# A change to a kernel

A Trainium2 kernel in Tile for eight cores. Each change is traced through the code before it is run; then its result is given, and at the end why.

## The inputs

From the reference program:

~~~python
D_MODEL = 2048
BATCH = 1
SEQ = 256
DEPTH = 1
HEAD_DIM = 128
N_HEADS_A = 8
N_HEADS_B = 8
D_A = N_HEADS_A * HEAD_DIM
D_B = N_HEADS_B * HEAD_DIM
D_MIX = D_A + D_B
IDX_HEADS = 16
IDX_DIM = 64
DSA_TOPK_MAX = 256
MOBA_BLOCK = 256
MOBA_TOPK_MAX = 3
DSA_Q_CHUNK = 64
MOBA_Q_CHUNK = 16
RMS_EPS = 1e-6
NEG_INF = -1e30
COL_WIDTHS = [D_A, D_A, D_A, D_A,
              IDX_HEADS * IDX_DIM, IDX_DIM, IDX_HEADS,
              D_B, D_B, D_B, D_B]
D_IN = sum(COL_WIDTHS)
COL_SPLITS = [int(s) for s in np.cumsum(COL_WIDTHS)[:-1]]
kernel_name = "hybrid_dsa_moba_adaln_block"
_drawn_inputs = setup_float32
def setup_float32(seed: int = 0) -> dict:
    key = jax.random.key(0)
    ks = jax.random.split(key, 12)
    nrm = jax.random.normal
    x = nrm(ks[0], (BATCH, SEQ, D_MODEL), jnp.float32)
    c = nrm(ks[1], (BATCH, D_MODEL), jnp.float32)
    w_ada = nrm(ks[2], (DEPTH, D_MODEL, 3 * D_MODEL), jnp.float32) * (0.5 * D_MODEL ** -0.5)
    b_ada = 0.01 * nrm(ks[3], (DEPTH, 3 * D_MODEL), jnp.float32)
    g_norm = 1.0 + 0.02 * nrm(ks[4], (DEPTH, D_MODEL), jnp.float32)
    w_in = nrm(ks[5], (DEPTH, D_MODEL, D_IN), jnp.float32) * D_MODEL ** -0.5
    q_norm_a = 1.0 + 0.02 * nrm(ks[6], (DEPTH, HEAD_DIM), jnp.float32)
    k_norm_a = 1.0 + 0.02 * nrm(ks[7], (DEPTH, HEAD_DIM), jnp.float32)
    k_norm_idx = 1.0 + 0.02 * nrm(ks[8], (DEPTH, IDX_DIM), jnp.float32)
    q_norm_b = 1.0 + 0.02 * nrm(ks[9], (DEPTH, HEAD_DIM), jnp.float32)
    k_norm_b = 1.0 + 0.02 * nrm(ks[10], (DEPTH, HEAD_DIM), jnp.float32)
    w_out = nrm(ks[11], (DEPTH, D_MIX, D_MODEL), jnp.float32) * D_MIX ** -0.5
    return {"x": x, "c": c, "w_ada": w_ada, "b_ada": b_ada, "g_norm": g_norm, "w_in": w_in,
            "q_norm_a": q_norm_a, "k_norm_a": k_norm_a, "k_norm_idx": k_norm_idx,
            "q_norm_b": q_norm_b, "k_norm_b": k_norm_b, "w_out": w_out}
def setup_float32(seed=0):
    import zlib
    import numpy as np
    out = dict(_drawn_inputs(seed))
    spreads = {}
    factors = {'b_ada': 7.178,
     'g_norm': 5.366,
     'q_norm_a': 8.0,
     'k_norm_a': 8.0,
     'k_norm_idx': 7.349,
     'q_norm_b': 8.0,
     'k_norm_b': 8.0}
    for name, (base, spread) in spreads.items():
        noise = np.random.default_rng([zlib.crc32(name.encode()), seed]).standard_normal(out[name].shape)
        drawn = base * np.exp(spread * noise) if base else spread * noise
        out[name] = __import__('jax').numpy.asarray(drawn.astype(out[name].dtype))
    for name, factor in factors.items():
        out[name] = (out[name] * factor).astype(out[name].dtype)
    return out
def setup_inputs():
    return {k: jnp.asarray(v).astype(jnp.bfloat16) for k, v in setup_float32(0).items()}
~~~

## The kernel

This version passes the check below.

~~~python
from concourse import mybir
import concourse.bass as bass
import numpy as np
BF = mybir.dt.bfloat16
F32 = mybir.dt.float32
F16 = mybir.dt.float16
AF = mybir.ActivationFunctionType
OP = mybir.AluOpType
AX = mybir.AxisListType
ALL = [list(range(8))]
M8 = ("core_a", "core_b", "hbm")
NEG = -1e30
def input_shard_spec():
    return {
        "x": (None, None, M8),
        "g_norm": (None, M8),
        "w_out": (None, None, M8),
    }
def _tables():
    h = np.arange(16)
    pc = np.zeros((8, 128, 12), np.float32)
    causal = np.zeros((8, 64, 128), np.float32)
    for j in range(8):
        pc[j, :, 0] = -(2.0 ** -(2 * (j % 4) + 1))
        pc[j, :, 1] = -(2.0 ** -(2 * (j % 4) + 2))
        pc[j, :, 2] = float(j < 4)
        pc[j, :, 3] = float(j >= 4)
        pc[j, 64 + h, 4 + (h // 2) % 4] = 1.0
        pc[j, 64 + h, 8 + (h // 8) * 2 + h % 2] = 1.0
        for u in range(2):
            for t in range(2):
                for i in range(16):
                    row = 128 * t + 16 * j + i
                    key = 128 * u + np.arange(128)
                    causal[j, 32 * u + 16 * t + i] = np.where(key <= row, 0.0, NEG)
    return pc, causal
def kernel(tc, ins, outs):
    nc = tc.nc
    out = outs[0]
    pc_np, causal_np = _tables()
    pc_d = nc.inline_tensor(pc_np, name="pct")
    causal_d = nc.inline_tensor(causal_np.astype(mybir.dt.np(BF)), name="causalt")
    SYNC = mybir.DependencyInfo(mybir.DependencyClass.Sync, mybir.DependencyReason.DATA)
    def after(a, b):
        tc.add_manual_dep(a.ins, b.ins.name, SYNC, reason="dma order")
    pid = nc.sync.partition_id()
    pida = nc.scalar.partition_id()
    w_in = ins["w_in"][0].rearrange("(k p) n -> p k n", p=128)
    w_idx = ins["w_in"][0].rearrange("(k t p) n -> p k t n", p=128, t=2)
    w_ada = ins["w_ada"][0].rearrange("(p k) n -> p k n", p=128)
    b_ada = ins["b_ada"]
    from contextlib import ExitStack
    ET = mybir.EngineType
    with ExitStack() as es:
        es.enter_context(tc.manual_schedule(engines={ET.PE, ET.Activation, ET.DVE, ET.SP}))
        sb = es.enter_context(tc.sbuf_pool(name="sb", bufs=1))
        pp = es.enter_context(tc.psum_pool(name="pp", bufs=8))
        def T(shape, dt, name):
            return sb.tile(shape, dt, name=name)
        def P(shape, dt=F32):
            return pp.tile(shape, dt, name="bank", tag="bank")
        def coll(name, dst, src, **kw):
            with tc.collective(replica_groups=ALL, shared_outs=[dst], sems=1, stream=name) as cc:
                inc = cc.remote_dma_broadcast_einops(dst, src, remote_sem=cc.sems[0], **kw)
                cc.wait_inc(cc.sems[0], inc, acquire=[dst])
        nc.scalar.preload_act_table_set("natural_log_exp_and_others")
        eps = T([128, 4], F32, "eps")
        nc.vector.memset(eps[:, 0:1], 1e-6)
        ones_bf = T([128, 512], BF, "ones_bf")
        nc.vector.memset(ones_bf[:], 1.0)
        ident_t = T([128, 128], F32, "ident")
        ident = ident_t[:]
        nc.vector.memset(ident, 1.0)
        nc.gpsimd.affine_select(out=ident, in_=ident, pattern=[[-1, 128]], compare_op=OP.is_equal, fill=0.0, base=0, channel_multiplier=1)
        ones_g = T([128, 128], F32, "ones_g")
        nc.vector.memset(ones_g[:], 1.0)
        rB = T([128, 128], BF, "rB")
        causal = T([128, 128], BF, "causal")
        ksq = T([128, 32], F32, "ksq")
        wl = T([128, 4, 32], F32, "wl")
        selp = T([128, 2, 128], F32, "selp")
        for z in (rB, causal, ksq, wl, selp):
            nc.vector.memset(z[:], 0.0)
        x_sb = T([128, 2, 256], BF, "x_sb")
        nc.scalar.dma_start(out=x_sb[:], in_=ins["x"][0].rearrange("(t p) n -> p t n", p=128))
        c_sb = T([128, 16], BF, "c_sb")
        nc.scalar.dma_start(out=c_sb[:], in_=ins["c"][0].rearrange("(p k) -> p k", p=128))
        ada = T([128, 2, 16, 256], BF, "ada")
        def load_ada(s, k0, k1):
            return nc.sync.dma_start(out=ada[:, s, k0:k1],
                                     in_=w_ada[:, k0:k1, bass.ds(pid * 256 + 2048 * s, 256)])
        load_ada(0, 0, 8)
        load_ada(0, 8, 12)
        ss = T([128, 2], F32, "ss")
        junk = T([128, 2, 256], F32, "junk")
        nc.scalar.activation(out=junk[:, 0], in_=x_sb[:, 0], func=AF.Square, accum_out=ss[:, 0:1])
        ss_op = nc.vector.scalar_tensor_tensor(out=junk[:, 1], in0=x_sb[:, 1], scalar=1.0, in1=x_sb[:, 1], op0=OP.mult, op1=OP.mult, accum_out=ss[:, 1:2])
        ssa = T([128, 8, 2], F32, "ssa")
        coll("X", ssa[:], ss[:], repeat="R p f -> S p R f")
        after(load_ada(0, 12, 16), ss_op)
        load_ada(1, 0, 8)
        pc = T([128, 12], F32, "pc")
        nc.sync.dma_start(out=pc[:], in_=pc_d[bass.ds(pid, 1)].rearrange("o p f -> p (o f)"))
        rA = T([4, 256], BF, "rA")
        nc.sync.dma_start(out=rA[0:3], in_=b_ada[0].rearrange("(s n) -> s n", s=3)[:, bass.ds(pid * 256, 256)])
        nc.sync.dma_start(out=rA[3:4], in_=ins["g_norm"][:, :])
        load_ada(1, 8, 16)
        widx = T([128, 2, 1104], BF, "widx")
        nc.sync.dma_start(out=widx[:], in_=w_idx[:, bass.ds(pid, 1), :, 4096:5200].rearrange("p o t n -> p (o t) n"))
        w4 = T([128, 4, 16, 256], BF, "w4")
        def load_w4(s, hf, k0=0, k1=8):
            k0, k1 = 8 * hf + k0, 8 * hf + k1
            return nc.sync.dma_start(
                out=w4[:, s, k0:k1],
                in_=w_in[:, k0:k1, bass.ds((pid // 4) * 4176 + pid * 256 + 1024 * s, 256)])
        load_w4(0, 0)
        for i, n in enumerate(["q_norm_a", "k_norm_a", "q_norm_b", "k_norm_b"]):
            nc.sync.dma_start(out=rB[i:i + 1], in_=ins[n][:, :])
        nc.sync.dma_start(out=rB[4:5, 0:64], in_=ins["k_norm_idx"][:, :])
        nc.sync.dma_start(out=causal[0:64], in_=causal_d[bass.ds(pid, 1)].rearrange("o p f -> p (o f)"))
        ident_bf = T([128, 128], BF, "ident_bf")
        nc.vector.tensor_copy(out=ident_bf[:], in_=ident)
        ss = T([128, 2], F32, "ss")
        junk = T([128, 256], F32, "junk")
        warm = P([128, 512])
        def heat(n):
            for _ in range(n):
                nc.tensor.matmul(warm[:], lhsT=ones_bf[:, 0:128], rhs=ones_bf[:], start=True, stop=True)
        dist = T([128, 2, 256], BF, "dist")
        nc.gpsimd.iota(dist[:], pattern=[[128, 2], [-1, 256]], base=0, channel_multiplier=1, allow_small_or_imprecise_dtypes=True)
        nc.gpsimd.affine_select(out=dist[:], in_=dist[:], pattern=[[128, 2], [-1, 256]], compare_op=OP.is_ge, fill=1e32, base=0, channel_multiplier=1)
        ce = T([128, 16], F32, "ce")
        nc.scalar.activation(out=ce[:], in_=c_sb[:], func=AF.Exp, scale=-1.0)
        nc.vector.tensor_scalar(out=ce[:], in0=ce[:], scalar1=1.0, scalar2=None, op0=OP.add)
        nc.vector.reciprocal(out=ce[:], in_=ce[:])
        cs = T([128, 16], F32, "cs")
        nc.vector.tensor_tensor(out=cs[:], in0=ce[:], in1=c_sb[:], op=OP.mult)
        chl = T([128, 16, 2], F16, "chl")
        nc.vector.tensor_copy(out=chl[:, :, 0], in_=cs[:])
        nc.vector.tensor_tensor(out=chl[:, :, 1], in0=cs[:], in1=chl[:, :, 0], op=OP.subtract)
        for u in range(2):
            nc.vector.tensor_reduce(out=selp[:, u, 32 * u:32 * u + 32], in_=ident.rearrange("p (b m) -> p m b", b=4), axis=AX.X, op=OP.add)
        aps = P([128, 2, 2, 2])
        def matvec(s, hf):
            for t in range(2):
                for k in range(8 * hf, 8 * hf + 8):
                    nc.tensor.matmul(aps[:, s, t], lhsT=ada[:, s, k, 128 * t:128 * t + 128], rhs=chl[:, k],
                                     start=(s == 0 and t == 0 and k == 0), stop=(k == 15), skip_group_check=True)
        matvec(0, 0)
        matvec(0, 1)
        sst = T([128, 2], F32, "sst")
        nc.vector.tensor_reduce(out=sst[:], in_=ssa[:].rearrange("p r t -> p t r"), axis=AX.X, op=OP.add)
        rstd = T([128, 2], F32, "rstd")
        nc.scalar.activation(out=rstd[:], in_=sst[:], func=AF.Ln, scale=1.0 / 2048, bias=eps[:, 0:1])
        nc.scalar.activation(out=rstd[:], in_=rstd[:], func=AF.Exp, scale=-0.5)
        xn = T([128, 2, 256], F32, "xn")
        for t in range(2):
            nc.vector.tensor_scalar(out=xn[:, t], in0=x_sb[:, t], scalar1=rstd[:, t:t + 1], scalar2=None, op0=OP.mult)
        xT = [P([128, 256]) for _ in range(2)]
        for t in range(2):
            for r in range(2):
                nc.tensor.transpose(xT[t][:, 128 * r:128 * r + 128], xn[:, r, 128 * t:128 * t + 128], ident)
        matvec(1, 0)
        vps = P([128, 2, 4], BF)
        for t in range(2):
            nc.tensor.transpose(vps[:, t], rA[:, 128 * t:128 * t + 128], ident_bf[0:4, 0:4])
        vec = T([128, 2, 4], F32, "vec")
        nc.vector.tensor_copy(out=vec[:], in_=vps[:])
        nc.vector.tensor_scalar(out=vec[:, :, 1], in0=vec[:, :, 1], scalar1=1.0, scalar2=None, op0=OP.add)
        bg1 = T([128, 2], F32, "bg1")
        nc.vector.tensor_tensor(out=bg1[:], in0=vec[:, :, 1], in1=vec[:, :, 3], op=OP.mult)
        shf = T([128, 2], F32, "shf")
        nc.vector.tensor_reduce(out=shf[:], in_=aps[:, 0], axis=AX.X, op=OP.add)
        nc.vector.tensor_tensor(out=shf[:], in0=shf[:], in1=vec[:, :, 0], op=OP.add)
        sident = T([128, 3, 128], BF, "sident")
        for i in range(3):
            nc.vector.tensor_scalar(out=sident[:, i], in0=ident, scalar1=pc[:, i:i + 1], scalar2=None, op0=OP.mult)
        heat(2)
        matvec(1, 1)
        heat(3)
        gsc = T([128, 2], F32, "gsc")
        nc.vector.tensor_reduce(out=gsc[:], in_=aps[:, 1], axis=AX.X, op=OP.add)
        for t in range(2):
            nc.vector.tensor_scalar(out=gsc[:, t:t + 1], in0=gsc[:, t:t + 1], scalar1=vec[:, t, 3:4], scalar2=bg1[:, t:t + 1], op0=OP.mult, op1=OP.add)
        hi = T([128, 2, 256], F16, "hi")
        lo = T([128, 2, 256], F16, "lo")
        h32 = T([128, 2, 256], F32, "h32")
        nc.scalar.activation(out=hi[:, 0], in_=xT[0][:], func=AF.Identity, scale=gsc[:, 0:1], bias=shf[:, 0:1])
        nc.vector.tensor_scalar(out=hi[:, 1], in0=xT[1][:], scalar1=gsc[:, 1:2], scalar2=shf[:, 1:2], op0=OP.mult, op1=OP.add)
        nc.scalar.activation(out=h32[:, 0], in_=xT[0][:], func=AF.Identity, scale=gsc[:, 0:1], bias=shf[:, 0:1])
        nc.vector.tensor_scalar(out=h32[:, 1], in0=xT[1][:], scalar1=gsc[:, 1:2], scalar2=shf[:, 1:2], op0=OP.mult, op1=OP.add)
        hT = T([128, 8, 2, 256], F16, "hT")
        coll("H", hT[:].rearrange("p r t n -> p r (t n)"), hi[:].rearrange("p t n -> p (t n)"), repeat="R p f -> S p R f")
        for t in range(2):
            nc.vector.tensor_tensor(out=lo[:, t], in0=h32[:, t], in1=hi[:, t], op=OP.subtract)
        def part(ps, lw, passes=(0, 1)):
            for i in passes:
                for t in range(2):
                    nc.tensor.matmul(ps, lhsT=lw(t), rhs=(hi, lo)[i][:, t], start=(i == 0 and t == 0), stop=(i == 1 and t == 1))
        def spread(eng, dst, ps):
            o = dst.rearrange("p s (t i) -> p t s i", t=2)
            i_ = ps.rearrange("p (t s i) -> p t s i", t=2, s=8)
            if eng == 0:
                return nc.vector.tensor_copy(out=o, in_=i_)
            return nc.scalar.copy(out=o, in_=i_)
        sk = T([80, 8, 32], F32, "sk")
        kps = P([80, 256])
        klw = lambda t: widx[:, t, 1024:1104]
        qps = {(0, b): P([128, 256]) for b in range(2)}
        qlw = lambda g, b: lambda t: widx[:, t, 512 * g + 128 * b:512 * g + 128 * b + 128]
        part(kps[:], klw, (0,))
        for b in range(2):
            part(qps[0, b][:], qlw(0, b), (0,))
        part(kps[:], klw, (1,))
        spread(0, sk[:], kps[:])
        rk = T([80, 8, 32], F32, "rk")
        coll("K", rk[:], sk[:], rearrange="R p S f -> S p R f")
        rq, sqs = [], []
        for g in range(2):
            sqs.append(T([128, 8, 4, 32], F32, f"sq{g}"))
            rq.append(T([128, 8, 4, 32], F32, f"rq{g}"))
        def q_part(g, b):
            if (g, b) in qps:
                part(qps[g, b][:], qlw(g, b), (1,))
            else:
                qps[g, b] = P([128, 256])
                part(qps[g, b][:], qlw(g, b))
            return spread(1 - b % 2, sqs[g][:, :, b], qps[g, b][:])
        def q_send(g):
            coll(f"Q{g}", rq[g][:].rearrange("p r a b -> p r (a b)"), sqs[g][:].rearrange("p s a b -> p s (a b)"), rearrange="R p S f -> S p R f")
        for b in range(4):
            q0_evac = q_part(0, b)
        q_send(0)
        after(load_w4(0, 1, 0, 4), q0_evac)
        for b in range(3):
            q_part(1, b)
        kw = T([80, 32], F32, "kw")
        nc.vector.tensor_reduce(out=kw[:], in_=rk[:].rearrange("p r b -> p b r"), axis=AX.X, op=OP.add)
        nc.vector.tensor_tensor(out=ksq[0:64], in0=kw[0:64], in1=kw[0:64], op=OP.mult)
        nc.vector.tensor_tensor(out=wl[64:80], in0=kw[64:80].unsqueeze(1).broadcast_to([16, 4, 32]), in1=pc[64:80, 4:8].unsqueeze(2).broadcast_to([16, 4, 32]), op=OP.mult)
        q_evac = q_part(1, 3)
        q_send(1)
        def proj(s, ps, k0, k1, hs=(0, 1)):
            for h in hs:
                for k in range(k0, k1):
                    nc.tensor.matmul(ps[:, h], lhsT=w4[:, s, k, 128 * h:128 * h + 128], rhs=hT[:, k // 2, k % 2],
                                     start=(k == 0 and h == 0), stop=(k == 15), skip_group_check=True)
        def qk_stats(s, ps):
            sq = T([128, 2, 256], BF, f"psq{s}")
            nc.scalar.activation(out=sq[:], in_=ps[:], func=AF.Square)
            raw = T([128, 2, 256], F32, f"raw{s}")
            if s == 0:
                nc.scalar.mul(raw[:], ps[:], gqk[:])
            else:
                nc.scalar.copy(out=raw[:], in_=ps[:])
            return sq, raw
        def qk_norm(s, sq, raw):
            ssp = P([128, 2, 256])
            nc.tensor.matmul(ssp[:], lhsT=ones_bf[:, 0:128], rhs=sq[:], start=True, stop=True)
            r = T([128, 2, 256], F32, f"pr{s}")
            nc.scalar.activation(out=r[:], in_=ssp[:], func=AF.Ln, scale=1.0 / 128, bias=eps[:, 0:1])
            nc.scalar.activation(out=r[:], in_=r[:], func=AF.Exp, scale=-0.5)
            o = T([128, 2, 256], F16, f"qkT{s}")
            nc.gpsimd.tensor_tensor(out=o[:], in0=raw[:], in1=r[:], op=OP.mult)
            return o
        qproj = P([128, 2, 256])
        kproj = P([128, 2, 256])
        proj(0, qproj, 0, 3, (0,))
        kss = P([128, 32])
        nc.tensor.matmul(kss[:], lhsT=ones_g[:], rhs=ksq[:], start=True, stop=True)
        wvp = P([128, 4])
        nc.tensor.matmul(wvp[:], lhsT=wl[:].rearrange("p b r -> p (b r)"), rhs=pc[:, 8:12], start=True, stop=True)
        nps = P([128, 5])
        nc.tensor.matmul(nps[:], lhsT=rB[:], rhs=ident_bf[:, 0:5], start=True, stop=True)
        nv = T([128, 5], F32, "nv")
        nc.vector.tensor_copy(out=nv[:], in_=nps[:])
        gsel = T([128, 2], F32, "gsel")
        nc.vector.tensor_scalar(out=gsel[:], in0=nv[:, 0:2], scalar1=pc[:, 2:3], scalar2=None, op0=OP.mult)
        gsel2 = T([128, 2], F32, "gsel2")
        nc.vector.scalar_tensor_tensor(out=gsel2[:], in0=nv[:, 2:4], scalar=pc[:, 3:4], in1=gsel[:], op0=OP.mult, op1=OP.add)
        gqk = T([128, 1], F32, "gqk")
        nc.vector.scalar_tensor_tensor(out=gqk[:], in0=gsel2[:, 0:1], scalar=128.0 ** -0.5, in1=gsel2[:, 1:2], op0=OP.mult, op1=OP.mult)
        proj(0, qproj, 3, 8, (0,))
        kr = T([64, 32], F32, "kr")
        nc.scalar.activation(out=kr[:], in_=kss[0:64], func=AF.Ln, scale=1.0 / 64, bias=eps[0:64, 0:1])
        nc.scalar.activation(out=kr[:], in_=kr[:], func=AF.Exp, scale=-0.5)
        kn = T([128, 32], F32, "kn")
        nc.vector.scalar_tensor_tensor(out=kn[0:64], in0=kw[0:64], scalar=nv[0:64, 4:5], in1=kr[:], op0=OP.mult, op1=OP.mult)
        kn_op = nc.vector.tensor_copy(out=kn[64:128], in_=kn[0:64])
        kall = T([128, 8, 32], F32, "kall")
        coll("KN", kall[:], kn[:], repeat="R p f -> S p R f")
        wv = T([128, 4], F32, "wv")
        nc.vector.tensor_copy(out=wv[:], in_=wvp[:])
        wo = T([128, 16, 256], BF, "wo")
        w_out = ins["w_out"][0].rearrange("(k p) n -> p k n", p=128)
        after(load_w4(0, 1, 4, 8), kn_op)
        for s, hf in ((1, 0), (1, 1), (3, 0), (3, 1), (2, 0), (2, 1)):
            load_w4(s, hf)
        nc.sync.dma_start(out=wo[:, 0:8], in_=w_out[:, 0:8])
        proj(0, qproj, 0, 8, (1,))
        proj(0, qproj, 8, 12)
        kv = kall[:].rearrange("p r (t i) -> p t r i", t=2)
        score = P([128, 128])
        nc.tensor.matmul(score[:], lhsT=ident_bf[:], rhs=causal[:], start=True, stop=False, skip_group_check=True)
        qTs = []
        for g in range(2):
            qTs.append(T([128, 4, 32], F32, f"qT{g}"))
            nc.vector.tensor_reduce(out=qTs[g][:], in_=rq[g][:].rearrange("p r a b -> p a b r"), axis=AX.X, op=OP.add)
        for g in range(2):
            lgs = [P([128, 256]) for _ in range(2)]
            for e in range(2):
                nc.tensor.matmul(lgs[e][:].rearrange("p (t r i) -> p t r i", t=2, r=8),
                                 lhsT=qTs[g][64 * e:64 * e + 64].rearrange("p b r -> p (b r)"),
                                 rhs=kv[64 * e:64 * e + 64], start=True, stop=True)
            rl = T([128, 256], F32, f"rl{g}")
            nc.scalar.activation(out=rl[:], in_=lgs[0][:], func=AF.Relu)
            a1 = T([128, 256], F32, f"a1{g}")
            a2 = T([128, 256], F32, f"a2{g}")
            if g == 0:
                nc.vector.tensor_scalar(out=a1[:], in0=lgs[1][:], scalar1=0.0, scalar2=wv[:, 1:2], op0=OP.max, op1=OP.mult)
                nc.vector.scalar_tensor_tensor(out=a2[:], in0=rl[:], scalar=wv[:, 0:1], in1=a1[:], op0=OP.mult, op1=OP.add)
                a20 = a2
            else:
                rl1 = T([128, 256], F32, "rl11")
                nc.scalar.activation(out=rl1[:], in_=lgs[1][:], func=AF.Relu)
                nc.vector.scalar_tensor_tensor(out=a1[:], in0=rl[:], scalar=wv[:, 2:3], in1=a20[:], op0=OP.mult, op1=OP.add)
                nc.vector.scalar_tensor_tensor(out=a2[:], in0=rl1[:], scalar=wv[:, 3:4], in1=a1[:], op0=OP.mult, op1=OP.add)
        proj(0, qproj, 12, 16)
        qst = qk_stats(0, qproj)
        def head_sum(a, last):
            for u in range(2):
                nc.tensor.matmul(score[:], lhsT=selp[:, u], rhs=a[:, 128 * u:128 * u + 128], start=False, stop=(last and u == 1), skip_group_check=True)
        head_sum(a2, True)
        proj(1, kproj, 0, 8, (0,))
        wk = T([64, 128], F32, "wk")
        tk = T([64, 64], F32, "tk")
        for i in range(8):
            src = score if i == 0 else wk
            nc.vector.max(out=tk[:, 8 * i:8 * i + 8], in_=src[0:64])
            if i < 7:
                nc.vector.match_replace(out=wk[:], in_to_replace=tk[:, 8 * i:8 * i + 8], in_values=src[0:64], imm_value=-3e38)
        tks = T([64, 64], F32, "tks")
        nc.vector.tensor_copy(out=tks[0:32], in_=tk[32:64])
        nc.vector.tensor_copy(out=tks[32:64], in_=tk[0:32])
        tm = T([64, 64], F32, "tm")
        nc.vector.tensor_tensor(out=tm[:], in0=tk[:], in1=tks[:, ::-1], op=OP.max)
        th = T([64, 1], F32, "th")
        nc.vector.tensor_reduce(out=th[:], in_=tm[:], axis=AX.X, op=OP.min)
        mk = T([64, 128], BF, "mk")
        mk_op = nc.vector.tensor_scalar(out=mk[:], in0=score[0:64], scalar1=th[:], scalar2=NEG, op0=OP.is_lt, op1=OP.mult)
        ma = T([128, 4, 128], BF, "ma")
        coll("M", ma[:], mk[:], repeat="R (a i) f -> S (R i) a f", sizes={"a": 4})
        after(nc.sync.dma_start(out=wo[:, 8:16], in_=w_out[:, 8:16]), mk_op)
        adag = T([128, 16, 256], BF, "adag")
        for hf in range(2):
            nc.sync.dma_start(out=adag[:, 8 * hf:8 * hf + 8], in_=w_ada[:, 8 * hf:8 * hf + 8, bass.ds(pid * 256 + 4096, 256)])
        proj(1, kproj, 0, 8, (1,))
        qT_ = qk_norm(0, *qst)
        proj(1, kproj, 8, 16)
        kst = qk_stats(1, kproj)
        zps = [P([128, 256]) for _ in range(2)]
        ze = T([128, 2, 256], F32, "ze")
        zs = T([128, 2, 256], F32, "zs")
        def zproj(hf, hs=(0, 1)):
            for h in hs:
                for k in range(8 * hf, 8 * hf + 8):
                    nc.tensor.matmul(zps[h][:], lhsT=w4[:, 3, k, 128 * h:128 * h + 128], rhs=hT[:, k // 2, k % 2],
                                     start=(k == 0), stop=(k == 15))
        zproj(0, (0,))
        kT_ = qk_norm(1, *kst)
        zproj(0, (1,))
        zproj(1)
        def silu_z(h, steps):
            e = ze[:, h]
            if 0 in steps:
                nc.vector.tensor_scalar(out=e, in0=zps[h][:], scalar1=-40.0, scalar2=None, op0=OP.max)
                nc.scalar.activation(out=e, in_=e, func=AF.Exp, scale=-1.0)
            if 1 in steps:
                nc.scalar.activation(out=e, in_=e, func=AF.Ln, bias=1.0)
            if 2 in steps:
                nc.scalar.activation(out=e, in_=e, func=AF.Exp, scale=-1.0)
        silu_z(0, (0, 1, 2))
        silu_z(1, (0, 1))
        vps2 = [P([128, 256]) for _ in range(2)]
        def vproj(t, k0, k1):
            for k in range(k0, k1):
                nc.tensor.matmul(vps2[t][:], lhsT=hT[:, k // 2, k % 2, 128 * t:128 * t + 128], rhs=w4[:, 2, k],
                                 start=(k == 0), stop=(k == 15))
        v = T([128, 2, 256], BF, "v")
        S = []
        mav = ma[:].rearrange("p (u t) f -> p t u f", t=2)
        for t in range(2):
            n = 128 * (t + 1)
            ps = P([128, 2, n])
            for h in range(2):
                nc.tensor.matmul(ps[:, h], lhsT=qT_[:, h, 128 * t:128 * t + 128], rhs=kT_[:, h, 0:n],
                                 start=(h == 0), stop=False, skip_group_check=True)
                nc.tensor.matmul(ps[:, h], lhsT=sident[:, h], rhs=dist[:, t, 0:n], start=False, stop=False, skip_group_check=True)
            S.append(ps)
        for t in range(2):
            for h in range(2):
                nc.tensor.matmul(S[t][:, h].rearrange("p (u f) -> p u f", f=128), lhsT=sident[:, 2], rhs=mav[:, t, 0:t + 1],
                                 start=False, stop=True, skip_group_check=True)
        pr, dgs, ys, ls, nms = [], [], [], [], []
        for t in range(2):
            nms.append(T([128, 2], F32, f"nm{t}"))
            nc.vector.tensor_reduce(out=nms[t][:], in_=S[t][:], axis=AX.X, op=OP.max, negate=True)
        for t in range(2):
            n = 128 * (t + 1)
            p = T([128, 2, n], BF, f"p{t}")
            l = T([128, 2], F32, f"l{t}")
            for h in range(2):
                nc.scalar.activation(out=p[:, h], in_=S[t][:, h], func=AF.Exp, bias=nms[t][:, h:h + 1], accum_out=l[:, h:h + 1])
            pr.append(p)
            ls.append(l)
            if t == 0:
                silu_z(1, (2,))
        for t in range(2):
            dgs.append(T([128, 2, 128], BF, f"dg{t}"))
        def inv(t):
            rl = T([128, 2], F32, f"rl_{t}")
            nc.vector.reciprocal(out=rl[:], in_=ls[t][:])
            return rl
        def diag(t, h, rl):
            nc.vector.tensor_scalar(out=dgs[t][:, h], in0=ident, scalar1=rl[:, h:h + 1], scalar2=None, op0=OP.mult)
        rl0 = inv(0)
        for h in range(2):
            diag(0, h, rl0)
        for h in range(2):
            nc.vector.tensor_tensor(out=zs[:, h], in0=zps[h][:], in1=ze[:, h], op=OP.mult)
        def transp(t):
            pT = T([128, 2, t + 1, 128], BF, f"pT{t}")
            ptps = [P([128, t + 1, 128]) for _ in range(2)]
            for h in range(2):
                for u in range(t + 1):
                    nc.tensor.matmul(ptps[h][:, u], lhsT=pr[t][:, h, 128 * u:128 * u + 128], rhs=dgs[t][:, h], start=True, stop=True)
            nc.vector.tensor_copy(out=pT[:, 0], in_=ptps[0][:])
            if t == 0:
                nc.vector.tensor_copy(out=pT[:, 1], in_=ptps[1][:])
            else:
                nc.scalar.copy(out=pT[:, 1], in_=ptps[1][:])
            return pT
        def values(t, pT):
            op_ = P([128, 2, 128])
            for h in range(2):
                for u in range(t + 1):
                    nc.tensor.matmul(op_[:, h], lhsT=v[:, u, 128 * h:128 * h + 128], rhs=pT[:, h, u], start=(u == 0), stop=(u == t))
            y = T([128, 2, 128], BF, f"y{t}")
            nc.vector.tensor_tensor(out=y[:], in0=op_[:], in1=zs[:, :, 128 * t:128 * t + 128], op=OP.mult)
            ya = T([128, 8, 2, 128], BF, f"ya{t}")
            coll(f"Y{t}", ya[:].rearrange("p r a b -> p r (a b)"), y[:].rearrange("p a b -> p (a b)"), repeat="R p f -> S p R f")
            ys.append(ya)
        gps = P([128, 2, 2])
        def gate_part(t):
            for k in range(16):
                nc.tensor.matmul(gps[:, t], lhsT=adag[:, k, 128 * t:128 * t + 128], rhs=chl[:, k],
                                 start=(k == 0 and t == 0), stop=(k == 15), skip_group_check=True)
        vproj(0, 0, 16)
        nc.scalar.copy(out=v[:, 0], in_=vps2[0][:])
        pT0 = transp(0)
        vproj(1, 0, 5)
        rl1 = inv(1)
        diag(1, 0, rl1)
        values(0, pT0)
        diag(1, 1, rl1)
        vproj(1, 5, 10)
        pT1 = transp(1)
        vproj(1, 10, 16)
        nc.scalar.copy(out=v[:, 1], in_=vps2[1][:])
        gate_part(0)
        values(1, pT1)
        gate_part(1)
        gcol = T([128, 2], F32, "gcol")
        nc.vector.tensor_reduce(out=gcol[:], in_=gps[:], axis=AX.X, op=OP.add)
        nc.vector.tensor_tensor(out=gcol[:], in0=gcol[:], in1=vec[:, :, 2], op=OP.add)
        gcb = T([128, 2], BF, "gcb")
        nc.vector.tensor_copy(out=gcb[:], in_=gcol[:])
        gcl = T([128, 2], F32, "gcl")
        nc.vector.tensor_tensor(out=gcl[:], in0=gcol[:], in1=gcb[:], op=OP.subtract)
        gd = T([128, 2, 2, 128], BF, "gd")
        for i in range(2):
            nc.vector.tensor_scalar(out=gd[:, 0, i], in0=ident, scalar1=gcol[:, i:i + 1], scalar2=None, op0=OP.mult)
            nc.scalar.activation(out=gd[:, 1, i], in_=ident, func=AF.Identity, scale=gcl[:, i:i + 1])
        gate = T([128, 256], F32, "gate")
        ogs = []
        for t in range(2):
            ops = [P([128, 128]) for _ in range(2)]
            for c in range(2):
                for k in range(16):
                    nc.tensor.matmul(ops[c][:], lhsT=ys[t][:, k // 2, k % 2], rhs=wo[:, k, 128 * c:128 * c + 128], start=(k == 0), stop=(k == 15))
                if t == 0 and c == 0:
                    gbp = P([128, 256])
                    for i in range(2):
                        nc.tensor.matmul(gbp[:], lhsT=ones_bf[:, 0:128], rhs=gd[:, i].rearrange("p a b -> p (a b)"), start=(i == 0), stop=(i == 1))
                    nc.scalar.copy(out=gate[:], in_=gbp[:])
            gy = T([128, 256], F32, f"gy{t}")
            og = T([128, 8, 256], BF, f"og{t}")
            for c in range(2):
                o = T([128, 128], BF, f"o{t}{c}")
                cs_ = slice(128 * c, 128 * c + 128)
                nc.vector.tensor_tensor(out=gy[:, cs_], in0=ops[c][:], in1=gate[:, cs_], op=OP.mult)
                o_op = nc.vector.tensor_tensor(out=o[:], in0=gy[:, cs_], in1=x_sb[:, t, cs_], op=OP.add)
                coll(f"O{t}{c}", og[:, :, cs_], o[:], repeat="R p f -> S p R f")
            ogs.append(og)
        for t in range(2):
            st = nc.sync.dma_start(out=out[0, 128 * t:128 * t + 128, :], in_=ogs[t][:].rearrange("p r f -> p (r f)"))
            if t == 0:
                after(st, o_op)
~~~

## The check

Each version is built for the chip and then run in the instruction-level simulator with its race detector on. The run must end, and the outputs must be finite and agree with the reference within bounds. A version can fail by a data race, a semaphore race, a deadlock, NaN or inf, wrong values, a read of memory that it has not written, or a refusal by the build. The simulator fills memory that was never written with NaN and refuses most reads of bytes that still belong to an earlier tile. Tile gives a tile its slot at its first write; tiles of one tag take their slots in the order in which the code first writes them, while other ready work may be reordered; a deadlock over slots is found when the kernel is built.

## Change 1, to the kernel above

~~~diff
--- before.py
+++ after.py
@@ -172,9 +172,6 @@
         shf = T([128, 2], F32, "shf")
         nc.vector.tensor_reduce(out=shf[:], in_=aps[:, 0], axis=AX.X, op=OP.add)
         nc.vector.tensor_tensor(out=shf[:], in0=shf[:], in1=vec[:, :, 0], op=OP.add)
-        sident = T([128, 3, 128], BF, "sident")
-        for i in range(3):
-            nc.vector.tensor_scalar(out=sident[:, i], in0=ident, scalar1=pc[:, i:i + 1], scalar2=None, op0=OP.mult)
         heat(2)
         matvec(1, 1)
         heat(3)
@@ -245,24 +242,10 @@
                 for k in range(k0, k1):
                     nc.tensor.matmul(ps[:, h], lhsT=w4[:, s, k, 128 * h:128 * h + 128], rhs=hT[:, k // 2, k % 2],
                                      start=(k == 0 and h == 0), stop=(k == 15), skip_group_check=True)
-        def qk_stats(s, ps):
+        def squares(s, ps):
             sq = T([128, 2, 256], BF, f"psq{s}")
             nc.scalar.activation(out=sq[:], in_=ps[:], func=AF.Square)
-            raw = T([128, 2, 256], F32, f"raw{s}")
-            if s == 0:
-                nc.scalar.mul(raw[:], ps[:], gqk[:])
-            else:
-                nc.scalar.copy(out=raw[:], in_=ps[:])
-            return sq, raw
-        def qk_norm(s, sq, raw):
-            ssp = P([128, 2, 256])
-            nc.tensor.matmul(ssp[:], lhsT=ones_bf[:, 0:128], rhs=sq[:], start=True, stop=True)
-            r = T([128, 2, 256], F32, f"pr{s}")
-            nc.scalar.activation(out=r[:], in_=ssp[:], func=AF.Ln, scale=1.0 / 128, bias=eps[:, 0:1])
-            nc.scalar.activation(out=r[:], in_=r[:], func=AF.Exp, scale=-0.5)
-            o = T([128, 2, 256], F16, f"qkT{s}")
-            nc.gpsimd.tensor_tensor(out=o[:], in0=raw[:], in1=r[:], op=OP.mult)
-            return o
+            return sq
         qproj = P([128, 2, 256])
         kproj = P([128, 2, 256])
         proj(0, qproj, 0, 3, (0,))
@@ -284,6 +267,10 @@
         kr = T([64, 32], F32, "kr")
         nc.scalar.activation(out=kr[:], in_=kss[0:64], func=AF.Ln, scale=1.0 / 64, bias=eps[0:64, 0:1])
         nc.scalar.activation(out=kr[:], in_=kr[:], func=AF.Exp, scale=-0.5)
+        db = T([128, 2, 3, 128], BF, "db")
+        for h in range(2):
+            nc.scalar.mul(db[:, h, 0], dist[:, 0, 0:128], pc[:, h:h + 1])
+            nc.scalar.mul(db[:, h, 1:3].rearrange("p u f -> p (u f)"), dist[:, 1], pc[:, h:h + 1])
         kn = T([128, 32], F32, "kn")
         nc.vector.scalar_tensor_tensor(out=kn[0:64], in0=kw[0:64], scalar=nv[0:64, 4:5], in1=kr[:], op0=OP.mult, op1=OP.mult)
         kn_op = nc.vector.tensor_copy(out=kn[64:128], in_=kn[0:64])
@@ -296,7 +283,7 @@
         after(load_w4(0, 1, 4, 8), kn_op)
         for s, hf in ((1, 0), (1, 1), (3, 0), (3, 1), (2, 0), (2, 1)):
             load_w4(s, hf)
-        nc.sync.dma_start(out=wo[:, 0:8], in_=w_out[:, 0:8])
+        nc.sync.dma_start(out=wo[:, 0:4], in_=w_out[:, 0:4])
         proj(0, qproj, 0, 8, (1,))
         proj(0, qproj, 8, 12)
         kv = kall[:].rearrange("p r (t i) -> p t r i", t=2)
@@ -326,12 +313,15 @@
                 nc.vector.scalar_tensor_tensor(out=a1[:], in0=rl[:], scalar=wv[:, 2:3], in1=a20[:], op0=OP.mult, op1=OP.add)
                 nc.vector.scalar_tensor_tensor(out=a2[:], in0=rl1[:], scalar=wv[:, 3:4], in1=a1[:], op0=OP.mult, op1=OP.add)
         proj(0, qproj, 12, 16)
-        qst = qk_stats(0, qproj)
+        qsq = squares(0, qproj)
+        q16 = T([128, 2, 256], F16, "q16")
+        nc.scalar.copy(out=q16[:], in_=qproj[:])
         def head_sum(a, last):
             for u in range(2):
                 nc.tensor.matmul(score[:], lhsT=selp[:, u], rhs=a[:, 128 * u:128 * u + 128], start=False, stop=(last and u == 1), skip_group_check=True)
+        proj(1, kproj, 0, 6, (0,))
         head_sum(a2, True)
-        proj(1, kproj, 0, 8, (0,))
+        proj(1, kproj, 6, 8, (0,))
         wk = T([64, 128], F32, "wk")
         tk = T([64, 64], F32, "tk")
         for i in range(8):
@@ -350,26 +340,40 @@
         mk_op = nc.vector.tensor_scalar(out=mk[:], in0=score[0:64], scalar1=th[:], scalar2=NEG, op0=OP.is_lt, op1=OP.mult)
         ma = T([128, 4, 128], BF, "ma")
         coll("M", ma[:], mk[:], repeat="R (a i) f -> S (R i) a f", sizes={"a": 4})
-        after(nc.sync.dma_start(out=wo[:, 8:16], in_=w_out[:, 8:16]), mk_op)
+        after(nc.sync.dma_start(out=wo[:, 4:16], in_=w_out[:, 4:16]), mk_op)
         adag = T([128, 16, 256], BF, "adag")
         for hf in range(2):
             nc.sync.dma_start(out=adag[:, 8 * hf:8 * hf + 8], in_=w_ada[:, 8 * hf:8 * hf + 8, bass.ds(pid * 256 + 4096, 256)])
         proj(1, kproj, 0, 8, (1,))
-        qT_ = qk_norm(0, *qst)
+        rqp = P([128, 2, 2])
+        for t in range(2):
+            for h in range(2):
+                nc.tensor.matmul(rqp[:, t, h:h + 1], lhsT=qsq[:, h, 128 * t:128 * t + 128], rhs=ones_bf[:, 0:1],
+                                 start=(t == 0 and h == 0), stop=True, skip_group_check=True)
+        rqn = T([128, 2, 2], F32, "rqn")
+        nc.scalar.activation(out=rqn[:], in_=rqp[:], func=AF.Ln, scale=1.0 / 128, bias=eps[:, 0:1])
+        nc.scalar.activation(out=rqn[:], in_=rqn[:], func=AF.Exp, scale=-0.5)
         proj(1, kproj, 8, 16)
-        kst = qk_stats(1, kproj)
+        ksq2 = squares(1, kproj)
+        kraw = T([128, 2, 256], F32, "kraw")
+        nc.scalar.mul(kraw[:], kproj[:], gqk[:])
         zps = [P([128, 256]) for _ in range(2)]
         ze = T([128, 2, 256], F32, "ze")
         zs = T([128, 2, 256], F32, "zs")
-        def zproj(hf, hs=(0, 1)):
-            for h in hs:
-                for k in range(8 * hf, 8 * hf + 8):
-                    nc.tensor.matmul(zps[h][:], lhsT=w4[:, 3, k, 128 * h:128 * h + 128], rhs=hT[:, k // 2, k % 2],
-                                     start=(k == 0), stop=(k == 15))
-        zproj(0, (0,))
-        kT_ = qk_norm(1, *kst)
-        zproj(0, (1,))
-        zproj(1)
+        def zproj(h, k0, k1):
+            for k in range(k0, k1):
+                nc.tensor.matmul(zps[h][:], lhsT=w4[:, 3, k, 128 * h:128 * h + 128], rhs=hT[:, k // 2, k % 2],
+                                 start=(k == 0), stop=(k == 15))
+        zproj(0, 0, 6)
+        ssp = P([128, 2, 256])
+        nc.tensor.matmul(ssp[:], lhsT=ones_bf[:, 0:128], rhs=ksq2[:], start=True, stop=True)
+        kr2 = T([128, 2, 256], F32, "kr2")
+        nc.scalar.activation(out=kr2[:], in_=ssp[:], func=AF.Ln, scale=1.0 / 128, bias=eps[:, 0:1])
+        nc.scalar.activation(out=kr2[:], in_=kr2[:], func=AF.Exp, scale=-0.5)
+        k16 = T([128, 2, 256], F16, "k16")
+        nc.vector.tensor_tensor(out=k16[:], in0=kraw[:], in1=kr2[:], op=OP.mult)
+        zproj(0, 6, 16)
+        zproj(1, 0, 8)
         def silu_z(h, steps):
             e = ze[:, h]
             if 0 in steps:
@@ -379,32 +383,42 @@
                 nc.scalar.activation(out=e, in_=e, func=AF.Ln, bias=1.0)
             if 2 in steps:
                 nc.scalar.activation(out=e, in_=e, func=AF.Exp, scale=-1.0)
-        silu_z(0, (0, 1, 2))
-        silu_z(1, (0, 1))
         vps2 = [P([128, 256]) for _ in range(2)]
         def vproj(t, k0, k1):
             for k in range(k0, k1):
                 nc.tensor.matmul(vps2[t][:], lhsT=hT[:, k // 2, k % 2, 128 * t:128 * t + 128], rhs=w4[:, 2, k],
                                  start=(k == 0), stop=(k == 15))
         v = T([128, 2, 256], BF, "v")
-        S = []
-        mav = ma[:].rearrange("p (u t) f -> p t u f", t=2)
-        for t in range(2):
-            n = 128 * (t + 1)
-            ps = P([128, 2, n])
-            for h in range(2):
-                nc.tensor.matmul(ps[:, h], lhsT=qT_[:, h, 128 * t:128 * t + 128], rhs=kT_[:, h, 0:n],
-                                 start=(h == 0), stop=False, skip_group_check=True)
-                nc.tensor.matmul(ps[:, h], lhsT=sident[:, h], rhs=dist[:, t, 0:n], start=False, stop=False, skip_group_check=True)
-            S.append(ps)
-        for t in range(2):
-            for h in range(2):
-                nc.tensor.matmul(S[t][:, h].rearrange("p (u f) -> p u f", f=128), lhsT=sident[:, 2], rhs=mav[:, t, 0:t + 1],
-                                 start=False, stop=True, skip_group_check=True)
-        pr, dgs, ys, ls, nms = [], [], [], [], []
-        for t in range(2):
+        qk = []
+        for t in range(2):
+            ps = P([128, 2, 128 * (t + 1)])
+            for h in range(2):
+                nc.tensor.matmul(ps[:, h], lhsT=q16[:, h, 128 * t:128 * t + 128], rhs=k16[:, h, 0:128 * (t + 1)],
+                                 start=(h == 0), stop=True, skip_group_check=True)
+            qk.append(ps)
+        zproj(1, 8, 16)
+        B, S = [], []
+        for t in range(2):
+            b = T([128, 2, t + 1, 128], BF, f"bias{t}")
+            for h in range(2):
+                (nc.vector, nc.gpsimd)[t].scalar_tensor_tensor(
+                    out=b[:, h], in0=ma[:, t::2][:, 0:t + 1] if t else ma[:, 0:1], scalar=pc[:, 2:3],
+                    in1=db[:, h, t:2 * t + 1], op0=OP.mult, op1=OP.add)
+            B.append(b)
+        nms = []
+        def scores(t):
+            sc = T([128, 2, 128 * (t + 1)], F32, f"sc{t}")
+            for h in range(2):
+                nc.vector.scalar_tensor_tensor(out=sc[:, h], in0=qk[t][:, h], scalar=rqn[:, t, h:h + 1],
+                                               in1=B[t][:, h].rearrange("p u f -> p (u f)"), op0=OP.mult, op1=OP.add)
+            S.append(sc)
             nms.append(T([128, 2], F32, f"nm{t}"))
-            nc.vector.tensor_reduce(out=nms[t][:], in_=S[t][:], axis=AX.X, op=OP.max, negate=True)
+            nc.vector.tensor_reduce(out=nms[t][:], in_=sc[:], axis=AX.X, op=OP.max, negate=True)
+        silu_z(0, (0, 1, 2))
+        scores(0)
+        silu_z(1, (0, 1))
+        scores(1)
+        pr, dgs, ys, ls = [], [], [], []
         for t in range(2):
             n = 128 * (t + 1)
             p = T([128, 2, n], BF, f"p{t}")
@@ -468,11 +482,11 @@
         vproj(1, 10, 16)
         nc.scalar.copy(out=v[:, 1], in_=vps2[1][:])
         gate_part(0)
-        values(1, pT1)
         gate_part(1)
         gcol = T([128, 2], F32, "gcol")
         nc.vector.tensor_reduce(out=gcol[:], in_=gps[:], axis=AX.X, op=OP.add)
         nc.vector.tensor_tensor(out=gcol[:], in0=gcol[:], in1=vec[:, :, 2], op=OP.add)
+        values(1, pT1)
         gcb = T([128, 2], BF, "gcb")
         nc.vector.tensor_copy(out=gcb[:], in_=gcol[:])
         gcl = T([128, 2], F32, "gcl")
~~~

### Trace

1. Hunks in order.
 - `sident` and its three DVE writes go.
 - `qk_stats`/`qk_norm` become `squares`, keeping only `psq{s}`.
 - `db` [128,2,3,128] BF is new, written by four ScalarE multiplies.
 - The `wo` loads split at 4 instead of 8.
 - `q16` (F16) is new, and six `kproj` matmuls move before `head_sum`.
 - A PSUM tile `rqp` [128,2,2] and `rqn` are new; `kraw`, `kr2` and `k16` replace the K normalisation; `zproj` takes (h, k0, k1).
 - `qk[t]` replaces the PSUM tiles `S[t]`; `bias{t}`, `sc{t}` and `scores` build scores in SBUF, and `silu_z` calls move.
 - `values(1, pT1)` moves after `gate_part(1)` and `gcol`.

2. Removed names: does any survivor use them? `sident` fed the `dist` and mask matmuls, both deleted; `mav` went with them. `qst`, `kst`, `qT_` and `kT_` had readers only in deleted lines. `S` is now `B, S = [], []` filled in `scores`; `nms` is bound just above it; `pr, dgs, ys, ls` are bound before their loops. No orphan name is left.

3. `db`. For h, slot 0 is `dist[:, 0, 0:128]` times `pc[:, h:h + 1]`, and slots 1 and 2 are `dist[:, 1]`, 256 columns into a [128,256] view. Shapes match. `dist` is written by the Pool `iota` and `affine_select`, and `pc` by its DMA, both far earlier; Tile tracks both. Values: slopes are negative powers of two, distances are at most 255, and the fill is 1e32, so bf16 products are exact for distances and finite (at most 5e31) for the fill.

4. Bias. For t=0: `ma[:, 0:1]` is [128,1,128], `db[:, h, 0:1]` the same, `b[:, h]` the same. For t=1: `ma[:, 1::2][:, 0:2]` takes blocks 1 and 3, `db[:, h, 1:3]` two blocks, out two blocks. The deleted `"p (u t) f -> p t u f"` put block 2u+t at (t,u): t=0 gives block 0, t=1 gives 1 and 3. The same blocks are selected. With `pc[:, 2:3]` equal to 1 or 0, the sum is mask plus distance, or distance alone, as before.

5. Is the t=1 op legal on Pool? All its operands are SBUF tiles, so the ban on GpSimd touching PSUM is not met. Start partitions are all 0. Whether the builder accepts `scalar_tensor_tensor` on that engine is something the Trainium skill does not say; the printed lines show Pool running `tensor_tensor`, `iota` and `affine_select`. This remains an uncertainty, not a finding.

6. Algebra of the scores. Before: (q·gqk·rq)·(k·rk). Now `q16` is raw q, `kraw` is `kproj` times `gqk`, and `k16` multiplies by `kr2`. `gqk` is per head dimension, which is the contraction dimension on both sides, so it may move to k. `rqn` depends only on the query, which is the output partition, so it may be applied by `scalar=rqn[:, t, h:h + 1]`. Is it on the right axis? `lhsT=qsq[:, h, 128 * t:128 * t + 128]` with `rhs=ones_bf[:, 0:1]` yields [128 queries, 1], the sum over 128 dimensions; Ln with 1/128 and Exp with -0.5 give the reciprocal RMS. F16 range: the norm weights near 8 make `gqk` about 5.7, so k entries are tens, and raw q entries are modest. No overflow, with the same 11-bit rounding on each side.

7. Accumulation bits. In `rqp`, only (0,0) starts; it clears the bank, and the other three write columns with clear bits and therefore overwrite, which the Trainium skill's PSUM page states for groups on disjoint columns. In `qk[t]`, h=0 starts and h=1 overwrites its own columns: 128 or 256 each, 512 fp32 at most, one bank. `score` and `kproj` sit in different banks, so the six interleaved matmuls disturb nothing.

8. PSUM slots, 8 of one tag. At the first `kproj` write: `qproj`, `score`, four `lgs`, then `kproj`, 7 at most; `kss`, `wvp` and `nps` have all readers earlier in code. Next `rqp` comes after the `lgs` readers. Then `zps[0]`, `ssp`, `zps[1]`, `qk[0]`, `qk[1]`: still held at `qk[1]` are the two `zps` and two `qk`, plus possibly `score`, whose last reader `mk` is earlier on DVE, and `kproj`, `rqp`, `ssp`, whose readers are earlier. Then `vps2[0]`, two `ptps`, `vps2[1]`, `op_`: could `qk` or `zps` block them? Their readers, `scores(t)`, `silu_z` and the `zs` products, all precede `vproj(0, 0, 16)` in code. `gps` is now followed by `op_` of t=1; `gcol` reads `gps` before `values(1)`, and gps needs only `adag`, `chl`. Every wait points backwards in code.

9. Engine cycles. DVE: `k16` after `mk`, bias 0 (waits `ma`), max for h=0, `scores(0)`, max for h=1, `scores(1)` (waits Pool). Pool waits `ma` and `db` only. PE: `ssp` waits ScalarE squares of `kproj`, already issued; `qk` waits `k16`, which waits `kr2`, which waits `ssp`; PE needs nothing later. `silu_z(1)` reads `zps[1]` after `zproj(1, 8, 16)`, written before it; step 2 of h=1 still runs in the `t == 0` branch after step 1. No cycle.

10. Score op operands: `in0=qk[t][:, h]` is the single PSUM tensor input, which a VectorE instruction may have; `in1` and `scalar` are SBUF. Out `sc` F32 has h and n as the Exp expects, and `bias=nms[t]` comes from `sc`. bf16 outputs here have no accumulation.

11. `wo`: 0:4 and 4:16 cover all 16 before `ops`; the second carries `after(..., mk_op)`. Space: about 11,008 bytes leave, 12,304 arrive; small growth. `values(1)` moved keeps collective order Y0, Y1.

12. Weighing: no race, unwritten read or slot cycle was found. The riskiest new access is the `rqn` scale on `qk`, closed by `lhsT=qsq[:, h, 128 * t:128 * t + 128]`, which puts queries on partitions. The remaining doubt is the Pool instruction of step 5. The forecast is that the version passes.

Verdict before the run: it passes the check (chance of passing: 80 in 100).

### Result

The version was refused by the build.

~~~text
ValueError: I-622: Engine Pool is invalid for TensorScalarPtr instruction. Must be DVE. A scalar_tensor_tensor runs only on the Vector engine (DVE), and the compiler refuses the program. Use nc.vector.scalar_tensor_tensor
~~~

## Trying a fix

I-622 names the engine Pool and the instruction TensorScalarPtr, which the builder emits for `scalar_tensor_tensor` and accepts only on DVE. The new bias loop picks its engine by `(nc.vector, nc.gpsimd)[t]`: t=0 goes to VectorE, t=1 to Pool, so the two t=1 calls, one for each head h, are refused. Step 5 left this point open as an uncertainty. A repair can compute mask times `pc[:, 2:3]` plus `db` for t=1 on VectorE. Splitting it into two Pool instructions would also need a scratch tile, so naming `nc.vector` for both t is the smaller patch. Every other printed `scalar_tensor_tensor` is already on `nc.vector`; the remaining Pool calls are `iota` and `affine_select`.

~~~diff
--- before.py
+++ after.py
@@ -402,5 +402,5 @@
             b = T([128, 2, t + 1, 128], BF, f"bias{t}")
             for h in range(2):
-                (nc.vector, nc.gpsimd)[t].scalar_tensor_tensor(
+                nc.vector.scalar_tensor_tensor(
                     out=b[:, h], in0=ma[:, t::2][:, 0:t + 1] if t else ma[:, 0:1], scalar=pc[:, 2:3],
                     in1=db[:, h, t:2 * t + 1], op0=OP.mult, op1=OP.add)
~~~

All four bias instructions now run on the engine the message demands, with the same SBUF operands and shapes. On VectorE they follow `mk` and `k16` and precede `scores(0)`; they wait only for `ma` and `db`, whose producers need nothing later, so no cycle forms. No tile or byte is added. The remaining risk is a second fault hidden by the refusal, such as precision of the F16 scores or an unchecked access pattern; passing is likely. Chance of passing: 87 in 100.

The patched version passed the check.

The run confirms that naming `nc.vector` for both t passes the check; the patched version was not run on a chip. The patch cures the fault and gives up only the t=1 bias on Pool, beside VectorE work. One claim fails. "would also need a scratch tile": two `tensor_tensor` instructions, the first with `pc[:, 2:3]` broadcast, could write the product into `b[:, h]` and add `db` in place; that form was not run.

## Why change 1 failed

The deciding rule, that `scalar_tensor_tensor` runs only on the Vector engine, comes from the message. Shapes and memory play no part, since all operands are SBUF tiles of matching shape. Before the change no bias instruction existed: TensorE added distance and mask into PSUM with `sident`, so the rule was never met on Pool.

On a chip. The build refuses this version, so no program exists and nothing reaches a chip.

The trace in hindsight. Step 5 reached the right line and left it open: "This remains an uncertainty, not a finding". It cited Pool running `tensor_tensor`, `iota` and `affine_select`, which does not show that Pool accepts a further operation. Step 12 then forecast a pass over that doubt. Step 9's "Pool waits `ma` and `db` only" leaves out `pc`, which the Pool instruction reads as its scalar; its DMA comes far earlier, so no cycle follows from it.

The printed code gave a hint but no rule: every `scalar_tensor_tensor` in the passing kernel is on `nc.vector`, and the only elementwise product on Pool is `nc.gpsimd.tensor_tensor(out=o[:]`, which has no pointer scalar. So the change put an operation and engine together for the first time. Knowing the builder's rule was needed to settle it.

Step 11 counts the space correctly. In bytes per partition, the arrivals `db` 1,536, `q16`, `k16` 1,024 each, `rqn` 16, `kraw`, `kr2` 2,048 each, `bias` 512 and 1,024, `sc` 1,024 and 2,048 give 12,304, which agrees; the leavers are `sident` 768, `raw` and `pr` 8,192 and `qkT` 2,048, together 11,008, which agrees too. Growth is 1,296 bytes, and the patched version adds none to it.

To carry over. When a change moves an operation to another engine, including through an index such as `(nc.vector, nc.gpsimd)[t]`, check that exact operation on that engine; `scalar_tensor_tensor` is accepted on DVE only, even where Pool accepts `tensor_tensor`.
